# A change to a kernel

A Trainium2 kernel in Tile. Each change is traced through the code before it is run; then its result is given, and at the end why.

## The inputs

From the reference program:

~~~python
D_MODEL = 1024
BATCH = 1
SEQ = 1024
DEPTH = 1
DEC_BATCH = 1
DEC_SEQ = 256
PAST_LEN = 128
GRID_W = 64
GDN_HEADS = 4
GDN_DK = 128
GDN_DV = 128
CONV_K = 5
CHUNK = 64
ATT_HEADS = 4
ATT_KV_HEADS = 2
ATT_HD = 128
ATT_GROUP = ATT_HEADS // ATT_KV_HEADS
Q_BLOCK = 128
ROPE_THETA = 10000.0
D_FF = 4 * D_MODEL
EPS = 1e-6
GDN_QK = GDN_HEADS * GDN_DK
GDN_VW = GDN_HEADS * GDN_DV
GDN_CONV_W = 2 * GDN_QK + GDN_VW
ATT_Q = ATT_HEADS * ATT_HD
ATT_KV = ATT_KV_HEADS * ATT_HD
MIX_WIDTH = GDN_VW + ATT_Q
IN_SIZES = (GDN_CONV_W, GDN_VW, GDN_HEADS, GDN_HEADS, GDN_HEADS, GDN_HEADS, ATT_Q, ATT_KV, ATT_KV)
IN_WIDTH = sum(IN_SIZES)
kernel_name = "hybrid_bidir_gdn_axial_gqa_encoder"
_drawn_inputs = setup_inputs
def setup_inputs(seed: int = 0) -> dict:
    key = jax.random.key(seed)
    ks = jax.random.split(key, 20)
    f32 = jnp.float32
    def gain(k, shape):
        return 1.0 + 0.1 * jax.random.normal(k, shape, f32)
    dt = jnp.exp(jax.random.uniform(ks[6], (DEPTH, 2, GDN_HEADS), f32, math.log(0.001), math.log(0.1)))
    dt_bias = dt + jnp.log(-jnp.expm1(-dt))
    A_log = jnp.log(jax.random.uniform(ks[7], (DEPTH, 2, GDN_HEADS), f32, 1.0, 16.0))
    return {
        "x_prompt": jax.random.normal(ks[0], (BATCH, SEQ, D_MODEL), f32),
        "x_sample": jax.random.normal(ks[1], (DEC_BATCH, DEC_SEQ, D_MODEL), f32),
        "norm_mix_pre": gain(ks[2], (DEPTH, D_MODEL)),
        "w_in": jax.random.normal(ks[3], (DEPTH, D_MODEL, IN_WIDTH), f32) * D_MODEL ** -0.5,
        "conv_w": jax.random.normal(ks[4], (DEPTH, CONV_K, GDN_CONV_W), f32) * CONV_K ** -0.5,
        "A_log_f": A_log[:, 0],
        "A_log_b": A_log[:, 1],
        "dt_bias_f": dt_bias[:, 0],
        "dt_bias_b": dt_bias[:, 1],
        "gdn_norm_w": gain(ks[8], (DEPTH, GDN_DV)),
        "q_norm_w": gain(ks[9], (DEPTH, ATT_HD)),
        "k_norm_w": gain(ks[10], (DEPTH, ATT_HD)),
        "w_out": jax.random.normal(ks[11], (DEPTH, MIX_WIDTH, D_MODEL), f32) * MIX_WIDTH ** -0.5,
        "norm_mix_post": gain(ks[12], (DEPTH, D_MODEL)),
        "norm_mlp_pre": gain(ks[13], (DEPTH, D_MODEL)),
        "w_up": jax.random.normal(ks[14], (DEPTH, D_MODEL, D_FF), f32) * D_MODEL ** -0.5,
        "w_down": jax.random.normal(ks[15], (DEPTH, D_FF, D_MODEL), f32) * D_FF ** -0.5,
        "norm_mlp_post": gain(ks[16], (DEPTH, D_MODEL)),
    }
def setup_inputs(seed=0):
    import zlib
    import numpy as np
    out = dict(_drawn_inputs(seed))
    spreads = {}
    factors = {'q_norm_w': 3.855, 'k_norm_w': 3.766}
    for name, (base, spread) in spreads.items():
        noise = np.random.default_rng([zlib.crc32(name.encode()), seed]).standard_normal(out[name].shape)
        drawn = base * np.exp(spread * noise) if base else spread * noise
        out[name] = __import__('jax').numpy.asarray(drawn.astype(out[name].dtype))
    for name, factor in factors.items():
        out[name] = (out[name] * factor).astype(out[name].dtype)
    return out
~~~

## The kernel

This version passes the check below. Parts that the changes do not touch are left out, as marked.

~~~python
import math
from contextlib import ExitStack
import numpy as np
import concourse.bass as bass
import concourse.tile as tile
from concourse import mybir
F32 = mybir.dt.float32
F32R = mybir.dt.float32r
BF16 = mybir.dt.bfloat16
I32 = mybir.dt.int32
AF = mybir.ActivationFunctionType
ALU = mybir.AluOpType
AX = mybir.AxisListType
PSUM = bass.MemoryType.PSUM
DRAM = bass.MemoryType.DRAM
DM = 1024
NT = 10
TOK = 1280
NPR = 8
H = 4
KD = 8
FF = 4096
EPS = 1e-6
MAGIC = float(0x5F3759DF)
SEQS = ((0, 8), (8, 2))
Q = 2
LA = 15
VP = 2
NPB = 2
WI = 11
UT = 8
ORDER = (
    "K0 K0 K0 K0 E0 E0 E0 E0 K1 E0 K1 S0 K1 K1 L0 E1 E1 V0 V0 E1 E1 L0 E1 K2 K2 K2 K2 E2 E2 E2 V1 E2 E2 "
    "V1 S1 K3 S2 K3 K3 L1 L1 V2 K3 L2 V2 V3 V3 E3 L2 a0 a0 E3 E3 a4 E3 E3 a4 S3 L3 a5 L3 a5 a6 a6 a1 a1 "
    "a2 a2 a3 a3 a7 a7"
)
def consts():
    idx = np.arange(128)
    ident = np.eye(128, dtype=np.float32)
    lt = (idx[:, None] < idx[None, :]).astype(np.float32)
    le = (idx[:, None] <= idx[None, :]).astype(np.float32)
    cst = np.concatenate([ident, lt, lt.T, le, le.T], axis=1)
    t = np.arange(1024)
    inv = 10000.0 ** (-np.arange(32, dtype=np.float64) / 32)
    row = inv[:, None] * (t // 64)[None, :]
    col = inv[:, None] * (t % 64)[None, :]
    cos = np.concatenate([np.cos(row)] * 2 + [np.cos(col)] * 2)
    sin = np.concatenate([-np.sin(row), np.sin(row), -np.sin(col), np.sin(col)])
    rope = np.stack([cos, sin], axis=1).astype(np.float32)
    return np.ascontiguousarray(cst), np.ascontiguousarray(rope)
def build(ctx, tc, I, O):
    nc = tc.nc
    V, S, G, T, SP = nc.vector, nc.scalar, nc.gpsimd, nc.tensor, nc.sync
    def pool(name, bufs=1, side=None, space=None):
        kw = {}
        if side:
            kw["side"] = side
        if space is not None:
            kw["space"] = space
        return tc.tile_pool(name=name, bufs=bufs, **kw)
    def f32(ap):
        return ap.bitcast(F32)
    def split(hi, lo, src, heng=None, leng=None):
        (S.copy if heng is None else heng)(hi, src)
        (V if leng is None else leng).tensor_tensor(lo, src, f32(hi), ALU.subtract)
    def rsqrt(p, out, ss, n, inv_n, tag, x_out=None):
        x = x_out if x_out is not None else p.tile([128, n], F32, tag=f"{tag}x", name=f"{tag}x")
        xh = p.tile([128, n], F32, tag=f"{tag}h", name=f"{tag}h")
        y = p.tile([128, n], F32, tag=f"{tag}y", name=f"{tag}y")
        t = p.tile([128, n], F32, tag=f"{tag}t", name=f"{tag}t")
# ... lines 71 to 74 left out
        for i in range(3):
            if n == 1:
                V.scalar_tensor_tensor(t, y, xh, y, ALU.mult, ALU.mult)
            else:
                V.tensor_tensor(t, y, y, ALU.mult)
                V.tensor_tensor(t, t, xh, ALU.mult)
            V.scalar_tensor_tensor(out if i == 2 else y, t, 1.5, y, ALU.add, ALU.mult)
    const = ctx.enter_context(pool("const"))
    gcs = ExitStack()
    gc = gcs.enter_context(pool("gc", side="right"))
    ps = ctx.enter_context(pool("ps", space=PSUM))
    pst = ExitStack()
    ps2 = [pst.enter_context(pool("ps2", space=PSUM))]
    dr = ctx.enter_context(pool("dr", space=DRAM))
    eps = const.tile([128, 1], F32, name="eps")
    G.memset(eps, EPS)
    z_d = dr.tile([TOK, 512], F32, name="z_d")
    aqkv_d = [dr.tile([128, TOK], F32, name=f"aqkv{j}_d") for j in range(6)]
    arot_d = [dr.tile([128, TOK], F32, name=f"arot{j}_d") for j in range(8)]
    scale = 128.0 ** -0.5
    og_d = dr.tile([TOK, 512], F32, name="og_d")
    vis_d = [dr.tile([128, NT, 9, 128], F32, name=f"vis{h}_d") for h in range(H)]
    oT_d = dr.tile([128, NT, 4, 128], F32, name="oT_d")
    x1_d = dr.tile([TOK, DM], F32, name="x1_d")
    def mm_tile(name="mm"):
        return ps.tile([128, 512], F32, tag="mm", name=name, bufs=3)
    def b_tile(tag, bufs, own=None):
        def get(name=None):
            return (own or ps2[0]).tile([128, 512], F32, tag=tag, name=name or tag, bufs=bufs)
        return get
    tr_tile = b_tile("tr", 2, ps)
    tq_tile = b_tile("tq", 1)
    iv_tile = b_tile("iv", 1)
    at_tile = b_tile("at", 1)
    ch_tile = b_tile("ch", 2)
    po_tile = b_tile("po", 1)
    pd_tile = b_tile("pd", 3)
    def x_rows(t):
        return I["x_prompt"][t * 128:(t + 1) * 128] if t < NPR else I["x_sample"][(t - NPR) * 128:(t - NPR + 1) * 128]
    def y_rows(t):
        return O["y_prompt"][t * 128:(t + 1) * 128] if t < NPR else O["y_sample"][(t - NPR) * 128:(t - NPR + 1) * 128]
    tstack = ExitStack()
    tp_ = tstack.enter_context(pool("tp"))
    hstack = ExitStack()
    hp = hstack.enter_context(pool("hp"))
    h_hi = hp.tile([128, KD, TOK], F32R, name="h_hi")
    h_lo = hp.tile([128, KD, TOK], F32R, name="h_lo")
    gates = gc.tile([128, NT, 16], F32, name="gates")
# ... lines 123 to 126 left out
    def x_load(t):
        x = xs.tile([128, DM], F32, tag="x", name="x", bufs=3)
        SP.dma_start(out=x, in_=x_rows(t))
        return x
    x = x_load(0)
    ident = const.tile([128, 128], F32, name="ident")
    SP.dma_start(out=ident, in_=I["c_cst"][:, 0:128])
    wpre = xs.tile([128, DM], F32, name="wpre")
    SP.dma_start(out=wpre, in_=I["norm_mix_pre"].partition_broadcast(128))
    def to_T(p, xn, d_hi, d_lo, t):
        for g in range(2):
            tp = tr_tile("xt")
            for k in range(4):
                T.transpose(tp[:, k * 128:(k + 1) * 128], xn[:, (g * 4 + k) * 128:(g * 4 + k + 1) * 128], ident)
            src = tp.rearrange("p (k c) -> p k c", k=4)
            hi = d_hi[:, g * 4:g * 4 + 4, t * 128:(t + 1) * 128]
            lo = d_lo[:, g * 4:g * 4 + 4, t * 128:(t + 1) * 128]
            split(hi, lo, src)
    def x_proc(t, x):
        junk = xs.tile([128, DM], F32, tag="junk", name="junk", bufs=1)
        ss = xs.tile([128, 1], F32, tag="ss", name="ss", bufs=3)
        S.activation(junk, x, AF.Square, accum_out=ss)
        rs = xs.tile([128, 1], F32, tag="rs", name="rs", bufs=3)
        rsqrt(xs, rs, ss, 1, 1.0 / DM, "n0")
        xn = xs.tile([128, DM], F32, tag="xn", name="xn", bufs=2)
        V.scalar_tensor_tensor(xn, x, rs, wpre, ALU.mult, ALU.mult)
        to_T(xs, xn, h_hi, h_lo, t)
    w_in = I["w_in"]
    def load_block(segs):
        wts = []
        for k in range(KD):
            raw = xp.tile([128, 512], F32, tag="wraw", name="wraw", bufs=4)
# ... lines 159 to 162 left out
            whi = xp.tile([128, 512], F32R, tag="whi", name="whi", bufs=8)
            wlo = xp.tile([128, 512], F32R, tag="wlo", name="wlo", bufs=8)
# ... lines 165 to 167 left out
    def nat_mm(t, wts):
        tk = slice(t * 128, (t + 1) * 128)
        pm = mm_tile("pn")
        for k in range(KD):
            whi, wlo = wts[k]
            T.matmul(pm, lhsT=h_hi[:, k, tk], rhs=whi, start=(k == 0), stop=False)
            T.matmul(pm, lhsT=h_hi[:, k, tk], rhs=wlo, start=False, stop=False)
            T.matmul(pm, lhsT=h_lo[:, k, tk], rhs=whi, start=False, stop=(k == KD - 1))
        return pm
    def nat_z(t, wts):
        tk = slice(t * 128, (t + 1) * 128)
        pm = nat_mm(t, wts)
        th = xp.tile([128, 512], F32, tag="th", name="th", bufs=2)
        S.activation(th, pm, AF.Tanh, scale=0.5)
        zs = xp.tile([128, 4, 128], F32, tag="zs", name="zs", bufs=2)
        V.scalar_tensor_tensor(zs.rearrange("p a b -> p (a b)"), th, 1.0, pm, ALU.add, ALU.mult)
        G.tensor_tensor(zs, zs, gw[:, None, :].to_broadcast([128, 4, 128]), ALU.mult)
        SP.dma_start(out=z_d[tk], in_=zs.rearrange("p a b -> p (a b)"))
    x_proc(0, x)
    wz = load_block([(1536, 512)])
    gw = gc.tile([128, 128], F32, name="gw")
    SP.dma_start(out=gw, in_=I["gdn_norm_w"].partition_broadcast(128))
# ... lines 190 to 194 left out
    incl = gc.tile([128, 2, 128], F32, name="incl")
    SP.dma_start(out=incl, in_=I["c_cst"][:, 384:640].rearrange("p (a b) -> p a b", a=2))
    m_le, m_ge = incl[:, 0], incl[:, 1]
    strict = gc.tile([128, 2, 128], F32R, name="strict")
    G.dma_start(out=strict, in_=I["c_cst"][:, 128:384].rearrange("p (a b) -> p a b", a=2))
    r_lt, r_gt = strict[:, 0], strict[:, 1]
    m_lt, m_gt = f32(r_lt), f32(r_gt)
    identr = gc.tile([128, 128], F32R, name="identr")
    V.tensor_copy(identr, ident)
    nmask = gc.tile([128, 2, 128], F32R, name="nmask")
    V.tensor_scalar(nmask, f32(strict), -1e30, None, ALU.mult)
    ones1 = gc.tile([128, 1], F32, name="ones1")
    G.memset(ones1, 1.0)
    ssa = gc.tile([128, 6, NT], F32, name="ssa")
    rsa = const.tile([128, 6, NT], F32, name="rsa")
    nsa = const.tile([128, 4, NT], F32, name="nsa")
    nw = gc.tile([128, 2, 2], F32, name="nw")
    rows = xp.tile([60, 128], F32, name="rows")
    SP.dma_start(out=rows, in_=I["conv_w"].rearrange("k (c p) -> (k c) p", p=128))
    nrow = xp.tile([2, 2, 128], F32, name="nrow")
    for i, nm in enumerate(("q_norm_w", "k_norm_w")):
        SP.dma_start(out=nrow[i:i + 1, 0], in_=I[nm][None, :])
# ... lines 217 to 224 left out
    cw = gc.tile([128, 5, 12], F32, name="cw")
    V.tensor_scalar(cw.rearrange("p k c -> p (k c)"), pw[:, 0:60], 0.5, None, ALU.mult)
    gw_raw = xp.tile([128, KD, 16], F32, name="gw_raw")
    SP.dma_start(out=gw_raw, in_=w_in[:, 2048:2064].rearrange("(k p) c -> p k c", p=128))
    gw2 = xp.tile([128, KD, 32], F32R, name="gw2")
    split(gw2[:, :, 0:16], gw2[:, :, 16:32], gw_raw)
    for t0, n in ((0, 512), (512, 512), (1024, 256)):
# ... lines 232 to 236 left out
        gT = xp.tile([32, 512], F32, tag="gT", name="gT", bufs=2)
# ... lines 238 to 242 left out
        pv = pt[:, :m * 32].rearrange("p (j c) -> p j c", j=m)
        tmp = xp.tile([128, 4, 16], F32, tag="gtmp", name="gtmp", bufs=2)
# ... lines 245 to 251 left out
    ab = gt.tile([128, 2, 8], F32, name="ab")
    for i, nm in enumerate(("A_log_f", "A_log_b", "dt_bias_f", "dt_bias_b")):
        SP.dma_start(out=ab[:, i // 2, (i % 2) * 4:(i % 2) * 4 + 4], in_=I[nm].partition_broadcast(128))
    na = gt.tile([128, 8], F32, name="na")
    S.activation(na, ab[:, 0], AF.Exp)
    V.tensor_scalar(na, na, -1.0, None, ALU.mult)
    NG = NT * 8
    beta = gc.tile([128, NT, 8], F32, name="beta")
    gg = gt.tile([128, NT, 8], F32, name="gg")
    gtmp = gt.tile([128, 4, NT, 8], F32, name="gtmp2")
# ... lines 262 to 281 left out
    gr = gc.tile([128, 2, NT, 8], F32R, name="gr")
    split(gr[:, 0], gr[:, 1], gg)
    ones = gt.tile([128, 128], F32, name="ones")
    G.memset(ones, 1.0)
    cum = gc.tile([128, 3, NT, 8], F32, name="cum")
    pc = tr_tile("pc")[:, 0:240].rearrange("p (a t c) -> p a t c", a=3, t=NT)
    for d in range(2):
        gd = gg[:, :, 4 * d:4 * d + 4]
# ... lines 290 to 292 left out
    negc = gc.tile([128, NT, 8], F32, name="negc")
    V.tensor_scalar(negc, cum[:, 0], -1.0, None, ALU.mult)
    gts.close()
    gp = gst.enter_context(pool("gp", side="right"))
    rqa = gc.tile([128, H, NT], F32, name="rqa")
    sca = gc.tile([128, H, NT, 2], F32, name="sca")
    X64 = gp.tile([128, NT, 64], F32, name="X64")
    G.memset(X64, 0.0)
    def col(t):
        return slice(t * 128 + (2 if t >= NPR else 0), t * 128 + (2 if t >= NPR else 0) + 128)
    def proj_T(c, dst, segs):
        wts = []
        for g in range(2):
            raw = tp_.tile([128, 4, 128], F32, tag="wraw", name="wraw", bufs=2)
            SP.dma_start(out=raw, in_=w_in[g * 512:(g + 1) * 512, c:c + 128].rearrange("(k p) c -> p k c", p=128))
            whi = tp_.tile([128, 4, 128], F32R, tag="whi", name="whi", bufs=3)
            wlo = tp_.tile([128, 4, 128], F32R, tag="wlo", name="wlo", bufs=3)
            split(whi, wlo, raw)
            wts.append((whi, wlo))
        for t0, n, c0 in segs:
            pm = mm_tile("pt")
            for k in range(KD):
                whi, wlo = (w[:, k % 4] for w in wts[k // 4])
                T.matmul(pm[:, :n], lhsT=whi, rhs=h_hi[:, k, t0:t0 + n], start=(k == 0), stop=False)
                T.matmul(pm[:, :n], lhsT=whi, rhs=h_lo[:, k, t0:t0 + n], start=False, stop=False)
                T.matmul(pm[:, :n], lhsT=wlo, rhs=h_hi[:, k, t0:t0 + n], start=False, stop=(k == KD - 1))
            S.copy(dst[:, c0:c0 + n], pm[:, :n])
    def sum_sq(p, tp, n, ss):
        for j in range(n):
            junk = p.tile([128, 128], BF16, tag="gj", name="gj", bufs=1)
            S.activation(junk, tp[:, j * 128:(j + 1) * 128], AF.Square, accum_out=ss[:, j:j + 1])
    att = {}
    def att_proj(j):
        if not att:
            rope = gp.tile([128, 2, 1282], F32, tag="qk", name="rope", bufs=2)[:, :, 0:1024]
            SP.dma_start(out=rope, in_=I["c_rope"])
            att[0] = rope
        rope = att[0]
        c = (2064 + j * 128, 2576 + (j - 4) * 128, 2832 + (j - 6) * 128)[max(0, j - 2) // 2]
        raw = tp_.tile([128, TOK], F32, tag="cp", name="araw", bufs=2)
        proj_T(c, raw, ((0, 512, 0), (512, 512, 512), (1024, 256, 1024)))
        if j < 6:
            SP.dma_start(out=aqkv_d[j], in_=raw)
            xw = tp_.tile([128, TOK], F32, tag="cy", name="axw", bufs=1)
            for b in range(4):
                SP.dma_start(out=xw[b * 32:b * 32 + 32], in_=aqkv_d[j][(b ^ 1) * 32:(b ^ 1) * 32 + 32])
        yield
        for t0 in range(0, NT, 4):
            n = min(4, NT - t0)
            tp = at_tile("at")
            for i in range(n):
                T.transpose(tp[:, i * 128:(i + 1) * 128], raw[:, (t0 + i) * 128:(t0 + i + 1) * 128], ident)
            if j < 6:
                sum_sq(gp, tp, n, ssa[:, j, t0:t0 + n])
            else:
                cs = slice(t0 * 128, (t0 + n) * 128)
                vn = gp.tile([128, 512], F32, tag="kn", name="avn", bufs=3)[:, :n * 128]
                S.copy(vn, tp[:, :n * 128])
                SP.dma_start(out=arot_d[j][:, cs], in_=vn)
        if j >= 6:
            return
        rs = rsa[:, j]
        rsqrt(gp, rs, ssa[:, j], NT, 1.0 / 128, "na")
        w = nw[:, j // 4]
        for c0, n in ((0, 1024), (1024, 256)):
            cs = slice(c0, c0 + n)
            V.scalar_tensor_tensor(raw[:, cs], raw[:, cs], w[:, 0:1], rope[:, 0, :n], ALU.mult, ALU.mult)
            V.scalar_tensor_tensor(xw[:, cs], xw[:, cs], w[:, 1:2], rope[:, 1, :n], ALU.mult, ALU.mult)
        G.tensor_tensor(raw, raw, xw, ALU.add)
        if j >= 4:
            for t0 in range(0, NT, 4):
                n = min(4, NT - t0)
                pr = at_tile("prk")
                for i in range(n):
                    T.matmul(pr[:, i * 128:(i + 1) * 128], lhsT=rs[:, t0 + i:t0 + i + 1].to_broadcast([128, 128]), rhs=ident,
                             start=True, stop=True)
                cs = slice(t0 * 128, (t0 + n) * 128)
                V.tensor_tensor(raw[:, cs], raw[:, cs], pr[:, :n * 128], ALU.mult)
        else:
            V.tensor_scalar(rs, rs, scale, None, ALU.mult)
            V.tensor_scalar(nsa[:, j], rs, -1.0, None, ALU.mult)
        SP.dma_start(out=arot_d[j], in_=raw)
    def conv_proj(ct, dst):
        cp = tp_.tile([128, 1286], F32, tag="cp", name="cp", bufs=2)
        for c0 in (0, 1026, 1284):
            G.memset(cp[:, c0:c0 + 2], 0.0)
        proj_T(ct * 128, cp, ((0, 512, 2), (512, 512, 514), (1024, 256, 1028)))
        yield
        y = tp_.tile([128, 1282], F32, tag="cy", name="cy", bufs=1)
        S.activation(y, cp[:, 0:1282], AF.Copy, scale=cw[:, 0, ct:ct + 1])
        S.activation(dst, cp[:, 4:1286], AF.Copy, scale=cw[:, 4, ct:ct + 1])
        for i in range(1, 4):
            V.scalar_tensor_tensor(y, cp[:, i:i + 1282], cw[:, i, ct:ct + 1], y, ALU.mult, ALU.add)
        G.tensor_tensor(y, y, dst, ALU.add)
        S.activation(dst, y, AF.Tanh)
        V.scalar_tensor_tensor(dst, dst, 1.0, y, ALU.add, ALU.mult)
    qks, irks, Cs, Rms = {}, {}, {}, {}
    def gdn_qk(h):
        qk = gp.tile([128, 2, 1282], F32, tag="qk", name="qk", bufs=2)
        qks[h] = qk
        yield from conv_proj(4 + h, qk[:, 1])
        ssq = gp.tile([128, 2, NT], F32, tag="ssq", name="ssq", bufs=2)
        for t0 in range(0, NT, 4):
            n = min(4, NT - t0)
            tp = tq_tile("kt")
            for j in range(n):
                T.transpose(tp[:, j * 128:(j + 1) * 128], qk[:, 1, col(t0 + j)], ident)
            sum_sq(gp, tp, n, ssq[:, 1, t0:t0 + n])
            for d in range(2):
                kn = gp.tile([128, 4, 128], F32, tag="kn", name="kn", bufs=3)
                for j in range(n):
                    S.activation(kn[:, j], tp[:, j * 128:(j + 1) * 128], AF.Copy,
                                 scale=cum[:, 1, t0 + j, 4 * d + h:4 * d + h + 1])
                SP.dma_start(out=vis_d[h][:, t0:t0 + n, 6 - 4 * d], in_=kn[:, :n])
        yield
        yield from conv_proj(h, qk[:, 0])
        for t0 in range(0, NT, 4):
            n = min(4, NT - t0)
            tp = tq_tile("qt")
            for j in range(n):
                T.transpose(tp[:, j * 128:(j + 1) * 128], qk[:, 0, col(t0 + j)], ident)
            sum_sq(gp, tp, n, ssq[:, 0, t0:t0 + n])
        for a in range(2):
            SP.dma_start(out=vis_d[h][:, 0:NPR, 3 + a], in_=qk[:, a, 0:1024].rearrange("p (t c) -> p t c", c=128))
            SP.dma_start(out=vis_d[h][:, NPR:, 3 + a], in_=qk[:, a, 1026:1282].rearrange("p (t c) -> p t c", c=128))
        xq = gp.tile([128, 2, NT], F32, tag="xq", name="xq", bufs=2)
        rqk = gp.tile([128, 2, NT], F32, tag="rqk", name="rqk", bufs=2)
        fl = lambda a: a.rearrange("p c t -> p (c t)")
        rsqrt(gp, fl(rqk), fl(ssq), 2 * NT, 1.0, "ng", x_out=fl(xq))
        rq = rqa[:, h]
        V.tensor_scalar(rq, rqk[:, 0], 128.0 ** -0.5, None, ALU.mult)
        irk = gp.tile([128, NT], F32, tag="irk", name="irk", bufs=2)
        V.tensor_tensor(irk, xq[:, 1], rqk[:, 1], ALU.mult)
        rk2 = gp.tile([128, NT], F32, tag="rk2", name="rk2", bufs=2)
        V.tensor_tensor(rk2, rqk[:, 1], rqk[:, 1], ALU.mult)
        sc = sca[:, h]
        for d in range(2):
            V.tensor_tensor(sc[:, :, d], beta[:, :, 4 * d + h], rk2, ALU.mult)
        irks[h] = irk
    def gdn_v(h):
        vT = gp.tile([128, 1282], F32, tag="vT", name="vT", bufs=1)
        yield from conv_proj(8 + h, vT)
        irk = irks[h]
        for t0 in range(0, NT, 4):
            n = min(4, NT - t0)
            tp = tq_tile("vt")
            for j in range(n):
                T.transpose(tp[:, j * 128:(j + 1) * 128], vT[:, col(t0 + j)], ident)
            vn = gp.tile([128, 4, 128], F32, tag="kn", name="vn", bufs=3)
            for j in range(n):
                S.activation(vn[:, j], tp[:, j * 128:(j + 1) * 128], AF.Copy, scale=irk[:, t0 + j:t0 + j + 1])
            SP.dma_start(out=vis_d[h][:, t0:t0 + n, 5], in_=vn[:, :n])
    def gdn_e(h):
        qk, sc = qks[h], sca[:, h]
        C = gp.tile([128, NT, 2, 128], F32, tag="C", name="C", bufs=2)
        for t0, n in ((0, 2), (2, 2), (4, 2), (6, 2), (8, 2)):
            E = gp.tile([128, 2, 2, 128], F32, tag="E", name="E", bufs=2)
            pe = tr_tile("pe").rearrange("p (d j c) -> p d j c", d=2, j=2)
            for d in range(2):
                T.matmul(pe[:, d], lhsT=identr, rhs=nmask[:, 1 - d:2 - d].to_broadcast([128, 2, 128]), start=True, stop=False)
                R = gp.tile([128, 2, 2, 128], F32R, tag="ER", name="ER", bufs=1)
                (G if d == 0 else V).tensor_tensor(
                    R, incl[:, d][:, None, None, :].to_broadcast([128, 2, 2, 128]),
                    f32(gr[:, :, t0:t0 + 2, 4 * d + h])[:, :, :, None].to_broadcast([128, 2, 2, 128]), ALU.mult)
# ... lines 457 to 459 left out
            A = gp.tile([128, 2, 2, 128], F32, tag="A", name="A", bufs=1)
            for j in range(n):
                t = t0 + j
                pk = tr_tile("pk")
                T.matmul(pk[:, 0:256], lhsT=qk[:, 1, col(t)], rhs=qk[:, :, col(t)], start=True, stop=True)
                V.tensor_tensor(A[:, j], E[:, :, j], pk[:, None, 0:128].to_broadcast([128, 2, 128]), ALU.mult)
                for d in range(2):
                    V.scalar_tensor_tensor(C[:, t, d], pk[:, 128:256], sc[:, t, d:d + 1], E[:, d, j], ALU.mult, ALU.mult)
            SP.dma_start(out=vis_d[h][:, t0:t0 + n, 0], in_=A[:, :, 1])
            SP.dma_start(out=vis_d[h][:, t0:t0 + n, 7], in_=A[:, :, 0])
            if t0 < 8:
                yield
        Cs[h] = C
    def gdn_sub(h):
        C = Cs[h]
        Cc = gp.tile([128, 2, NT, 32], F32, tag="Cc", name="Cc", bufs=1)
        for b in range(4):
            bs = slice(32 * b, 32 * b + 32)
            S.mul(Cc[bs], C[bs, :, :, bs].rearrange("p t d c -> p d t c"), -1.0)
        Ct = gp.tile([128, NT, 32], F32, tag="Ct", name="Ct", bufs=1)
        V.transpose(Ct.rearrange("p t c -> p (t c)"), Cc[:, 0].rearrange("p t c -> p (t c)"))
        c_d = dr.tile([128, 2, NT, 32], F32, tag="c_d", name="c_d", bufs=2)
        SP.dma_start(out=c_d[:, 0], in_=Ct)
        SP.dma_start(out=c_d[:, 1], in_=Cc[:, 1])
        Rm = gp.tile([80, 32, 32], F32, tag="Rm", name="Rm", bufs=2)
        for b in range(4):
            SP.dma_start(out=Rm[20 * b:20 * b + 20], in_=c_d[32 * b:32 * b + 32].rearrange("j d t i -> (d t) j i"))
        G.memset(Rm.rearrange("p a b -> p (a b)")[:, 0:1024:33], 1.0)
        for p in range(31, 0, -1):
            n = 32 - p
            prod = gp.tile([80, 256], F32, tag="prod", name="prod", bufs=2)
            pv = prod[:, :p * n].rearrange("q (j c) -> q j c", j=p)
            V.tensor_tensor(pv, Rm[:, p, 0:p][:, :, None].to_broadcast([80, p, n]), Rm[:, p:p + 1, p:].to_broadcast([80, p, n]), ALU.mult)
            V.tensor_tensor(Rm[:, 0:p, p:], Rm[:, 0:p, p:], pv, ALU.add)
            G.memset(Rm[:, p, 0:p], 0.0)
        Rms[h] = Rm
        yield
    def gdn_lev(h):
        C, Rm = Cs[h], Rms[h]
        r_d = dr.tile([80, 32, 32], F32, tag="r_d", name="r_d", bufs=2)
        SP.dma_start(out=r_d, in_=Rm)
        Rc = gp.tile([128, 2, NT, 32], F32, tag="Rc", name="Rc", bufs=1)
        for b in range(4):
            bs = slice(32 * b, 32 * b + 32)
            SP.dma_start(out=Rc[bs].rearrange("j d t i -> j (d t) i"), in_=r_d[20 * b:20 * b + 20].rearrange("n j i -> j n i"))
        Rt = gp.tile([128, 2, NT, 32], F32, tag="Rt", name="Rt", bufs=1)
        fl4 = lambda a: a.rearrange("p d t c -> p (d t c)")
# ... lines 507 to 509 left out
        def blk(b, n=32):
            return slice(n * b, n * b + n)
        SD = (((0, 1), (2, 3)), ((1, 0), (3, 2)))
        ph = iv_tile("ph")[:, 0:320].rearrange("p (t c) -> p t c", t=NT)
        for t in range(NT):
            for d in range(2):
                for s, e in SD[d]:
                    T.matmul(ph[blk(e), t], lhsT=C[blk(s), t, d, blk(e)], rhs=Xc[d][blk(s), t], start=True, stop=True)
        Hs = gp.tile([128, NT, 32], F32, tag="Hs", name="Hs", bufs=1)
        S.copy(Hs, ph)
        py = iv_tile("py")[:, 0:320].rearrange("p (t c) -> p t c", t=NT)
        for t in range(NT):
            for d in range(2):
                for s, e in SD[d]:
                    T.matmul(py[blk(s), t], lhsT=Hs[blk(e), t], rhs=Yc[d][blk(e), t], start=True, stop=True)
        px = iv_tile("px")[:, 0:320].rearrange("p (t c) -> p t c", t=NT)
        for t in range(NT):
            for d in range(2):
# ... lines 528 to 539 left out
        H2 = gp.tile([128, NT, 64], F32, tag="H2", name="H2", bufs=1)
        for t0 in (0, 5):
# ... lines 542 to 547 left out
        for t0 in (0, 5):
# ... lines 549 to 555 left out
        SP.dma_start(out=vis_d[h][:, :, 1], in_=C[:, :, 1])
        SP.dma_start(out=vis_d[h][:, :, 8], in_=C[:, :, 0])
    FN = dict(K=gdn_qk, V=gdn_v, E=gdn_e, S=gdn_sub, L=gdn_lev, a=att_proj)
# ... lines 559 to 567 left out
    gp = gst.enter_context(pool("gs", side="right"))
    def vis_load(h, i, ts):
        both = []
        for d in range(2):
            vis = gp.tile([128, 6, 128], F32, tag="vis", name="vis", bufs=10)
            src = vis_d[h][:, ts[d], 3 - 3 * d:9 - 3 * d]
            for a, b in ((0, 6),) if i else ((2, 6),) if d == 0 else ((0, 3), (5, 6)):
                SP.dma_start(out=vis[:, a:b], in_=src[:, a:b])
            both.append(vis)
        return both
# ... lines 578 to 580 left out
    def load_rot(j, c0, n, hi, lo, leng):
        x = ap.tile([128, 512], F32, tag="ax", name="ax", bufs=3)[:, :n]
        SP.dma_start(out=x, in_=arot_d[j][:, c0:c0 + n])
        split(hi, lo, x, leng=leng)
    def load_k(kv):
        hi = ap.tile([128, TOK], F32R, tag="k_hi", name="k_hi", bufs=2)
        lo = ap.tile([128, TOK], F32R, tag="k_lo", name="k_lo", bufs=2)
        for c0, n in ((0, 512), (512, 512), (1024, 256)):
            load_rot(4 + kv, c0, n, hi[:, c0:c0 + n], lo[:, c0:c0 + n], V)
        return hi, lo
    def load_v(kv):
        hi = ap.tile([128, NT, 128], F32R, tag="v_hi", name="v_hi", bufs=2)
        lo = ap.tile([128, NT, 128], F32R, tag="v_lo", name="v_lo", bufs=2)
        fl = lambda a: a.rearrange("p t c -> p (t c)")
        for c0, n in ((0, 512), (512, 512), (1024, 256)):
            load_rot(6 + kv, c0, n, fl(hi)[:, c0:c0 + n], fl(lo)[:, c0:c0 + n], V)
        return hi, lo
    def s_tile():
        return ps.tile([128, 512], F32, tag="mm", name="ps_s", bufs=3)
    def p_slots():
        while True:
            for tag, n in (("wraw", 2), ("whi", 3), ("wlo", 3)):
                for _ in range(n):
                    yield tp_.tile([128, 512], F32, tag=tag, name="P", bufs=n)
            for _ in range(NPB):
                yield ap.tile([128, 512], F32, tag="P", name="P", bufs=NPB)
            for tag, n in (("cp", 2), ("cy", 1)):
                for _ in range(n):
                    x = tp_.tile([128, 2, 512], F32, tag=tag, name="P", bufs=n)
                    yield x[:, 0]
                    yield x[:, 1]
    P_slots = p_slots()
    def att_S(k, qc, j, t0, n, q0, q):
# ... lines 614 to 618 left out
        mx = ap.tile([128, 2], F32, tag="mx", name="mx", bufs=4)
        sm = ap.tile([128, 2], F32, tag="sm", name="sm", bufs=4)
# ... lines 621 to 641 left out
    def att_PV(v, t0, n, c, Ps, po):
        v_hi, v_lo = v
        w = len(Ps) * 128
        tp = tr_tile("ptr")
        for i, Pt in enumerate(Ps):
            T.transpose(tp[:, i * 128:(i + 1) * 128], Pt[c // 4][:, c % 4 * 128:c % 4 * 128 + 128], ident)
        p_hi = ap.tile([128, 512], F32R, tag="p_hi", name="p_hi", bufs=3)
        p_lo = ap.tile([128, 512], F32R, tag="p_lo", name="p_lo", bufs=3)
        split(p_hi[:, :w], p_lo[:, :w], tp[:, :w])
        T.matmul(po[:, :w], lhsT=v_hi[:, t0 + c], rhs=p_hi[:, :w], start=(c == 0), stop=False)
        T.matmul(po[:, :w], lhsT=v_hi[:, t0 + c], rhs=p_lo[:, :w], start=False, stop=False)
        T.matmul(po[:, :w], lhsT=v_lo[:, t0 + c], rhs=p_hi[:, :w], start=False, stop=(c == n - 1))
    groups = [(kv, g, t0, n, q0) for kv in range(2) for g in range(2) for t0, n in SEQS for q0 in range(t0, t0 + n, 4)]
    NGR = len(groups)
    ks, vs_, qcs, pend = {}, {}, {}, {}
    def load_q(i):
        kv, g, t0, n, q0 = groups[i]
        w = min(4, n) * 128
        hi = ap.tile([128, 512], F32R, tag="q_hi", name="q_hi", bufs=3)
        lo = ap.tile([128, 512], F32R, tag="q_lo", name="q_lo", bufs=3)
        load_rot(2 * kv + g, q0 * 128, w, hi[:, :w], lo[:, :w], G)
        qcs[i] = (hi, lo)
    def all_S():
        for i, (kv, g, t0, n, q0) in enumerate(groups):
            pend[i] = []
            for q in range(q0, q0 + min(4, n)):
                pend[i].append(att_S(ks[kv], qcs[i], 2 * kv + g, t0, n, q0, q))
                yield
    stream = all_S()
    def open_S(i):
        return sum(len(x) for j, p in pend.items() if j >= i for x in p)
    def need_S(i):
        while i < NGR and len(pend.get(i, ())) < min(4, groups[i][3]):
            next(stream)
# ... lines 676 to 682 left out
    oa = gp.tile([128, NT, H, 128], F32, name="oa")
    seen = {}
    state = {}
    def step(h, q, i, ts, n):
# ... lines 687 to 695 left out
        if i:
# ... lines 697 to 701 left out
            o1 = gp.tile([128, 2, 128], F32, tag="o1", name="o1", bufs=3)
            for d in range(2):
                hd = 4 * d + h
                r = gp.tile([128, 128], F32, tag="r", name="r", bufs=4)
# ... lines 706 to 711 left out
        vt = gp.tile([128, 2, 128], F32, tag="vt", name="vt", bufs=3)
# ... lines 713 to 715 left out
        if not last:
            for d in range(2):
                T.matmul(p3[:, d], lhsT=vs[d][2], rhs=vt[:, d], start=True, stop=True)
            Sn = gp.tile([128, 2, 128], F32, tag="St", name="St", bufs=10)
# ... lines 720 to 741 left out
    def finish(ts):
        zt = gp.tile([128, 2, H, 128], F32, tag="zt", name="zt", bufs=2)
        so = gp.tile([128, 2, H], F32, tag="so", name="so", bufs=2)
        for i, t in enumerate(ts):
            SP.dma_start(out=zt[:, i], in_=z_d[t * 128:(t + 1) * 128].rearrange("p (h c) -> p h c", h=H))
            for h in range(H):
                junk = gp.tile([128, 128], BF16, tag="gj", name="gj", bufs=1)
                S.activation(junk, oa[:, t, h], AF.Square, scale=rqa[:, h, t:t + 1], accum_out=so[:, i, h:h + 1])
        ro = gp.tile([128, 2, H], F32, tag="ro", name="ro", bufs=2)
# ... lines 751 to 758 left out
        for q, (t0, n) in enumerate(SEQS):
# ... lines 760 to 770 left out
    wraw = [wo.tile([128, DM], F32, tag="wo_lo", name=f"wo_raw{k}", bufs=KD + 1) for k in range(KD)]
    for k in range(KD):
        SP.dma_start(out=wraw[k], in_=I["w_out"][k * 128:(k + 1) * 128])
    def convert_w():
        for k in range(KD):
            whi = wo.tile([128, DM], F32R, name=f"wo_hi{k}")
            wlo = wo.tile([128, DM], F32R, tag="wo_lo", name=f"wo_lo{k}", bufs=KD + 1)
            split(whi, wlo, wraw[k])
            wts.append((whi, wlo))
            yield
    wcv = convert_w()
    def out_prep(t):
        tk = slice(t * 128, (t + 1) * 128)
        o_hi = wo.tile([128, 8, 128], F32R, tag="o_hi", name="o_hi", bufs=2)
        o_lo = wo.tile([128, 8, 128], F32R, tag="o_lo", name="o_lo", bufs=2)
        og = wo.tile([128, 512], F32, tag="og", name="og", bufs=1)
        SP.dma_start(out=og, in_=og_d[tk])
        tp = ch_tile("otr")
# ... lines 789 to 791 left out
        oa_t = wo.tile([128, 4, 128], F32, tag="oat", name="oa_t", bufs=1)
        SP.dma_start(out=oa_t, in_=oT_d[:, t])
        split(o_hi[:, 4:8], o_lo[:, 4:8], oa_t)
        return o_hi, o_lo
    wpo = wo.tile([128, DM], F32, name="wpo")
    SP.dma_start(out=wpo, in_=I["norm_mix_post"].partition_broadcast(128))
    def out_mm(t, o_hi, o_lo, p):
        ss = p.tile([128, 3], F32, tag="ss", name="ss", bufs=2)
        mix = p.tile([128, DM], F32, tag="mix", name="mix", bufs=1 if p is wo else 2)
# ... lines 801 to 812 left out
    for i, (kv, g, t0, n, q0) in enumerate(groups):
# ... lines 814 to 831 left out
        ot = ap.tile([128, 512], F32, tag="ot", name="ot", bufs=2)
        S.copy(ot[:, :w], po[:, :w])
        SP.dma_start(out=oT_d[:, q0:q0 + nq, kv * 2 + g], in_=ot[:, :w].rearrange("p (t c) -> p t c", t=nq))
# ... lines 835 to 839 left out
    HT = NT // 2
    HW = HT * 128
    SW = HW // 2
    NP = FF // 256
    ma = ctx.enter_context(pool("ma"))
    u0 = ctx.enter_context(pool("u0"))
    def place(p, i):
        return p, f"p{i}"
    def p_tile5(slot, shape=(4, SW), name="m", dt=F32):
        return slot[0].tile([128, *shape], dt, tag=slot[1], name=name, bufs=1)
    UP = ((0, 0), (1, 1), (4, 5), (5, 6), (3, 4), (6, 2), (2, 3))
# ... lines 851 to 857 left out
    wpm = pp.tile([128, DM], F32, name="wpm")
    SP.dma_start(out=wpm, in_=I["norm_mlp_pre"].partition_broadcast(128))
    def rsqrt_dm(p, ss):
        r = p.tile([128, 4], F32, tag="rsq", name="rsq", bufs=2)
        S.activation(r[:, 0:1], ss, AF.Sqrt, scale=1.0 / DM, bias=eps)
        V.tensor_scalar(r[:, 1:2], ss, -0.5 / DM, -0.5 * EPS, ALU.mult, ALU.add)
        yield
        V.reciprocal(r[:, 0:1], r[:, 0:1])
        V.scalar_tensor_tensor(r[:, 2:3], r[:, 0:1], r[:, 1:2], r[:, 0:1], ALU.mult, ALU.mult)
        V.scalar_tensor_tensor(r[:, 3:4], r[:, 2:3], 1.5, r[:, 0:1], ALU.add, ALU.mult)
        return r[:, 3:4]
    def run(g):
        try:
            while True:
                next(g)
        except StopIteration as e:
            return e.value
    def x_tile(t):
        x = pp.tile([128, DM], F32, tag="x", name="x", bufs=1)
        SP.dma_start(out=x, in_=x_rows(t))
        return x
    def out_norm(t, x, ss, mix):
        tk = slice(t * 128, (t + 1) * 128)
        V.tensor_tensor(ss[:, 0:1], ss[:, 0:1], ss[:, 1:2], ALU.add)
        rs = yield from rsqrt_dm(pp, ss[:, 0:1])
        V.scalar_tensor_tensor(x, mix, rs, x, ALU.mult, ALU.add)
        SP.dma_start(out=x1_d[tk], in_=x)
        S.activation(mix, x, AF.Square, accum_out=ss[:, 2:3])
        yield
        rs = yield from rsqrt_dm(pp, ss[:, 2:3])
        V.scalar_tensor_tensor(mix, x, rs, wpm, ALU.mult, ALU.mult)
    def halves(t):
        c0 = t % HT * 128
        for i in range(2):
            lo, n = max(c0, i * SW), min(c0 + 128, i * SW + SW) - max(c0, i * SW)
            if n > 0:
                yield i, slice(lo - i * SW, lo - i * SW + n), slice(lo - c0, lo - c0 + n)
# ... lines 895 to 914 left out
    def prep_m(j, i, leng=None):
        mh[j, i] = p_tile5(h_slot[j, i], name="mh", dt=F32R)
        ml[j, i] = p_tile5(mspare[0], name="ml", dt=F32R)
        split(mh[j, i], ml[j, i], mc[j, i], leng=leng)
        mtag[j, i], mspare[0] = mspare[0], m_slot[j, i]
    NF = 6
    PASSES = [*((p, (0,)) for p in range(NF)), *((p, (0, 1)) for p in range(NF, NP)), *((p, (1,)) for p in range(NF))]
    raws = {}
    def up_raw(n):
        p = PASSES[n][0]
        raws[n] = (u1 if n % 2 else u0).tile([128, KD, 256], F32, tag="uraw", name="uraw", bufs=1)
        SP.dma_start(out=raws[n], in_=I["w_up"][:, p * 256:(p + 1) * 256].rearrange("(k p) c -> p k c", p=128))
    NM = 6
# ... lines 928 to 969 left out
    def p_tile():
        nprod[0] += 1
        return (pd_tile, pd_tile, pd_tile, mm_tile, mm_tile, mm_tile, tr_tile, tr_tile)[(nprod[0] - 1) % 8]("pd")
    r_d = [dr.tile([128, NP, HW], F32, name=f"r{j}_d") for j in range(7)]
    a21_d = dr.tile([128, Q, HW], F32, name="a21_d")
    seq = [(n, i) for n in range(len(PASSES)) for i in range(7)]
    ua = {}
    def up_sums(n):
        a11, a12, a21, a22 = (raws[n][:, k:k + 4, f:f + 128] for f in (0, 128) for k in (0, 4))
        s = [uw.tile([128, 4, 128], F32, tag=f"us{x}", name="us", bufs=1) for x in range(4)]
        ua[n] = [a11, a12, a22, *s]
        eng = V if PASSES[n][1] != (0, 1) else G
        eng.tensor_tensor(s[0], a21, a22, ALU.add)
        eng.tensor_tensor(s[1], s[0], a11, ALU.subtract)
        eng.tensor_tensor(s[2], a11, a21, ALU.subtract)
        eng.tensor_tensor(s[3], a12, s[1], ALU.subtract)
    def up_w(n, i):
        if n not in ua:
            up_sums(n)
        hi = uw.tile([128, 4, 128], F32R, tag="uhi", name="uhi", bufs=3)
        lo = uw.tile([128, 4, 128], F32R, tag="ulo", name="ulo", bufs=3)
        split(hi, lo, ua[n][UP[i][0]])
        return hi, lo
    def up_mm(w, b, i):
        pm = p_tile()[:, :SW]
        for k in range(4):
            T.matmul(pm, lhsT=w[0][:, k], rhs=mh[b, i][:, k], start=(k == 0), stop=False)
            T.matmul(pm, lhsT=w[1][:, k], rhs=mh[b, i][:, k], start=False, stop=False)
            T.matmul(pm, lhsT=w[0][:, k], rhs=ml[b, i][:, k], start=False, stop=(k == 3))
        return pm
    def u_tile(tag):
        return ur.tile([128, SW], F32, tag=tag, name=tag, bufs=2)
    def relu2(x):
        S.activation(x, x, AF.Relu)
        S.activation(x, x, AF.Square)
# ... lines 1005 to 1007 left out
        def out(j, x):
            SP.dma_start(out=r_d[j][:, p, h * SW:h * SW + SW], in_=x)
# ... lines 1010 to 1048 left out
    DN = ((0, "b11", ((1, 1), (0, 0))), (1, "b21", ((0, 0),)), (5, "t3", ((1, 1), (0, 1))), (6, "b22", ((0, 1),)),
          (3, "t1", ((1, 1), (1, 0))), (2, "t4", ((1, 0),)), (4, "t2", ((1, 1),)))
    NC = NP // Q
    PART = [NP - Q - Q * n for n in range(NC)]
    NS = 7 * (NC - 1)
    slots = {}
    def ring(name, n, shape, dt=F32):
        return p_tile5(slots[name][n % len(slots[name])], shape, name, dt)
# ... lines 1057 to 1078 left out
    def r_src(n, s):
        return r_d[DN[s % 7][0]][:, PART[n]:PART[n] + Q]
    def down_r(s):
        fr[s] = ring("fr", s, (Q, HW))
        SP.dma_start(out=fr[s], in_=r_src(s // 7, s))
    def w_split(n, name, hi):
        raw, slot = db[n].pop(name)
        lo = p_tile5(db[n]["spare"], (Q, 512), "dl", F32R)
        split(hi, lo, raw, leng=G)
        db[n]["spare"] = slot
        return hi, lo
    def down_prep(s):
        n, i = divmod(s, 7)
        fo[s] = hi, lo = ring("fhi", s, (Q, HW), F32R), ring("flo", s, (Q, HW), F32R)
        S.copy(hi, fr[s])
        if i % 2:
            G.tensor_tensor(lo, fr[s], f32(hi), ALU.subtract)
        dw[s] = w_split(n, DN[i][1], ring("dhi", s, (Q, 512), F32R))
        yield
        if i % 2 == 0:
            V.tensor_tensor(lo, fr[s], f32(hi), ALU.subtract)
        del fr[s]
    def half(t, d):
        return acc[t][:, d * 512:(d + 1) * 512]
    seen_acc = set()
    def prod(r, w, c, targets):
        pm = p_tile()
        tk = slice(c * 128, c * 128 + 128)
# ... lines 1107 to 1163 left out
    acc = [ac.tile([128, DM], F32, name=f"acc{t}") for t in range(NT)]
    lrow, lwt, lraw = {}, {}, {}
    lslots = []
    def last_row(x):
        src = a21_d if x == (1, 0) else r_d[{(0, 0): 0, (0, 1): 1, (1, 1): 2}[x]][:, :Q]
        raw = (u0, u1)[len(lrow) % 2].tile([128, Q, HW], F32, tag="uraw", name="lr", bufs=1)
        SP.dma_start(out=raw, in_=src)
        lrow[x] = hi, lo = [p_tile5(lslots.pop(0), (Q, HW), "lrow", F32R) for _ in range(2)]
        split(hi, lo, raw)
    def last_w(x):
        raw, slot = lraw[x]
        lwt[x] = hi, lo = [p_tile5(lslots.pop(0), (Q, 512), "lwt", F32R) for _ in range(2)]
        split(hi, lo, raw, leng=G)
        lslots.append(slot)
# ... lines 1178 to 1207 left out
    SP.dma_start(out=wpf, in_=I["norm_mlp_post"].partition_broadcast(128))
    def rows_of(c, h):
        for g in range(2):
            lo, hi = max(c * 128, g * SW), min(c * 128 + 128, g * SW + SW)
            if hi > lo:
                t0 = g * HW + h * SW + lo - g * SW
                yield slice(lo - c * 128, hi - c * 128), t0, t0 + hi - lo
    def y_out(t0, t1, cs):
        return O["y_prompt"][t0:t1, cs] if t1 <= NPR * 128 else O["y_sample"][t0 - NPR * 128:t1 - NPR * 128, cs]
    def x1_tiles(c):
        x = (u1, u0)[c % 2].tile([128, 2, DM], F32, tag="uraw", name="x1", bufs=1)
        for h in range(2):
            for rs, t0, t1 in rows_of(c, h):
                SP.dma_start(out=x[rs, h], in_=x1_d[t0:t1])
        return x
    def fix(c):
        G.tensor_tensor(half(c, 1), half(c + HT, 1), half(c, 1), ALU.subtract)
        G.tensor_tensor(half(c + HT, 0), half(c + HT, 1), half(c + HT, 0), ALU.subtract)
    def rest(c, h, ss):
        t = c + h * HT
        last = (c, h) == (HT - 1, 1)
        r = ac.tile([128, 4], F32, tag="rsq", name="rsq", bufs=3)
# ... lines 1230 to 1250 left out
    for c in range(HT):
        tk = slice(c * 128, c * 128 + 128)
        for h in range(2):
            ss = ac.tile([128, 2], F32, tag="ss", name="ss", bufs=3)
# ... lines 1255 to 1273 left out
_INS = [
# ... lines 1275 to 1277 left out
_OUTS = {"y_prompt": (1024, DM), "y_sample": (256, DM)}
def kernel(**inputs):
# ... lines 1280 to 1282 left out
    arrays, I, O = {}, {}, {}
    cst, rope = consts()
    host = {k: np.ascontiguousarray(inputs[k][0]) for k in _INS}
    host["c_cst"], host["c_rope"] = cst, rope
    for name, a in host.items():
        arrays[f"in_{name}"] = a
        I[name] = nc.dram_tensor(f"in_{name}", a.shape, F32, kind="ExternalInput").ap()
    for name, shape in _OUTS.items():
        O[name] = nc.dram_tensor(f"out_{name}", shape, F32, kind="ExternalOutput").ap()
# ... lines 1292 to 1297 left out
~~~

## The check

Each version is built for the chip and then run in the instruction-level simulator with its race detector on. The run must end, and the outputs must be finite and agree with the reference within bounds. A version can fail by a data race, a semaphore race, a deadlock, NaN or inf, wrong values, a read of memory that it has not written, or a refusal by the build. The simulator fills memory that was never written with NaN and refuses most reads of bytes that still belong to an earlier tile. Tile gives a tile its slot at its first write; tiles of one tag take their slots in the order in which the code first writes them, while other ready work may be reordered; a deadlock over slots is found when the kernel is built. The race detector takes semaphore waits and drains, with what follows from them, as order. Queue order serves between TensorE's matmuls and transposes, except in the row-tile case below; on another engine it does not order a compute instruction's write after an earlier compute instruction's read, whatever the distance. It also counts as data races, when nothing orders them, two engines on one PSUM bank and 32-partition quadrant, reads included; two matmuls from different row tiles of one tiling mode into one bank and quadrant; and two Pool instructions in which different Q7 cores both read or both write the same 16 partitions, the cores being counted from each operand's start partition. A wait on an engine's compute instruction covers its earlier compute instructions. Most reads of SBUF or PSUM bytes last written under another tensor's name are refused, padding included.

## Change 1, to the kernel above

~~~diff
--- before.py
+++ after.py
@@ -30,9 +30,9 @@
 WI = 11
 UT = 8
 ORDER = (
-    "K0 K0 K0 K0 E0 E0 E0 E0 K1 E0 K1 S0 K1 K1 L0 E1 E1 V0 V0 E1 E1 L0 E1 K2 K2 K2 K2 E2 E2 E2 V1 E2 E2 "
-    "V1 S1 K3 S2 K3 K3 L1 L1 V2 K3 L2 V2 V3 V3 E3 L2 a0 a0 E3 E3 a4 E3 E3 a4 S3 L3 a5 L3 a5 a6 a6 a1 a1 "
-    "a2 a2 a3 a3 a7 a7"
+    "K0 K0 K0 V0 K0 K0 V0 E0 K1 E0 V0 E0 E0 K1 E0 K1 a6 K1 K1 a6 E1 a7 E1 E1 a7 E1 E1 V1 S0 K2 S0 V1 S0 K2 S0 V1 S0 K2 "
+    "S0 K2 S0 K2 S0 K3 L0 L0 K3 L1 L1 E2 V2 E2 K3 E2 K3 E2 V2 K3 E2 V2 V3 E3 E3 V3 E3 a4 E3 V3 E3 a4 S1 a5 S1 a5 S1 a0 "
+    "S1 S1 a0 S1 a1 S1 S1 a1 L2 L2 a2 L3 L3 a2 a3 a3"
 )
 def consts():
     idx = np.arange(128)
@@ -103,9 +103,7 @@
             return (own or ps2[0]).tile([128, 512], F32, tag=tag, name=name or tag, bufs=bufs)
         return get
     tr_tile = b_tile("tr", 2, ps)
-    tq_tile = b_tile("tq", 1)
-    iv_tile = b_tile("iv", 1)
-    at_tile = b_tile("at", 1)
+    tq_tile = iv_tile = at_tile = b_tile("fx", 3)
     ch_tile = b_tile("ch", 2)
     po_tile = b_tile("po", 1)
     pd_tile = b_tile("pd", 3)
@@ -323,11 +321,11 @@
             S.activation(junk, tp[:, j * 128:(j + 1) * 128], AF.Square, accum_out=ss[:, j:j + 1])
     att = {}
     def att_proj(j):
-        if not att:
+        if not att and j < 6:
             rope = gp.tile([128, 2, 1282], F32, tag="qk", name="rope", bufs=2)[:, :, 0:1024]
             SP.dma_start(out=rope, in_=I["c_rope"])
             att[0] = rope
-        rope = att[0]
+        rope = att.get(0)
         c = (2064 + j * 128, 2576 + (j - 4) * 128, 2832 + (j - 6) * 128)[max(0, j - 2) // 2]
         raw = tp_.tile([128, TOK], F32, tag="cp", name="araw", bufs=2)
         proj_T(c, raw, ((0, 512, 0), (512, 512, 512), (1024, 256, 1024)))
@@ -390,7 +388,12 @@
     def gdn_qk(h):
         qk = gp.tile([128, 2, 1282], F32, tag="qk", name="qk", bufs=2)
         qks[h] = qk
-        yield from conv_proj(4 + h, qk[:, 1])
+        pk_, pq_ = conv_proj(4 + h, qk[:, 1]), conv_proj(h, qk[:, 0])
+        next(pk_)
+        yield
+        next(pq_)
+        next(pk_, None)
+        yield
         ssq = gp.tile([128, 2, NT], F32, tag="ssq", name="ssq", bufs=2)
         for t0 in range(0, NT, 4):
             n = min(4, NT - t0)
@@ -405,7 +408,8 @@
                                  scale=cum[:, 1, t0 + j, 4 * d + h:4 * d + h + 1])
                 SP.dma_start(out=vis_d[h][:, t0:t0 + n, 6 - 4 * d], in_=kn[:, :n])
         yield
-        yield from conv_proj(h, qk[:, 0])
+        next(pq_, None)
+        yield
         for t0 in range(0, NT, 4):
             n = min(4, NT - t0)
             tp = tq_tile("qt")
@@ -432,6 +436,7 @@
     def gdn_v(h):
         vT = gp.tile([128, 1282], F32, tag="vT", name="vT", bufs=1)
         yield from conv_proj(8 + h, vT)
+        yield
         irk = irks[h]
         for t0 in range(0, NT, 4):
             n = min(4, NT - t0)
@@ -450,17 +455,22 @@
             pe = tr_tile("pe").rearrange("p (d j c) -> p d j c", d=2, j=2)
             for d in range(2):
                 T.matmul(pe[:, d], lhsT=identr, rhs=nmask[:, 1 - d:2 - d].to_broadcast([128, 2, 128]), start=True, stop=False)
-                R = gp.tile([128, 2, 2, 128], F32R, tag="ER", name="ER", bufs=1)
-                (G if d == 0 else V).tensor_tensor(
-                    R, incl[:, d][:, None, None, :].to_broadcast([128, 2, 2, 128]),
-                    f32(gr[:, :, t0:t0 + 2, 4 * d + h])[:, :, :, None].to_broadcast([128, 2, 2, 128]), ALU.mult)
+                R = gp.tile([128, 2, 2, 128], F32R, tag="ER", name="ER", bufs=2)
+                gd = f32(gr[:, :, t0:t0 + 2, 4 * d + h])
+                if d == 0:
+                    for i in range(2):
+                        for j in range(2):
+                            S.activation(R[:, i, j], incl[:, d], AF.Copy, scale=gd[:, i, j:j + 1])
+                else:
+                    V.tensor_tensor(R, incl[:, d][:, None, None, :].to_broadcast([128, 2, 2, 128]),
+                                    gd[:, :, :, None].to_broadcast([128, 2, 2, 128]), ALU.mult)
                 for i in range(2):
                     T.matmul(pe[:, d], lhsT=(r_gt, r_lt)[d], rhs=R[:, i], start=False, stop=(i == 1))
             S.activation(E, pe, AF.Exp)
             A = gp.tile([128, 2, 2, 128], F32, tag="A", name="A", bufs=1)
             for j in range(n):
                 t = t0 + j
-                pk = tr_tile("pk")
+                pk = tq_tile("pk")
                 T.matmul(pk[:, 0:256], lhsT=qk[:, 1, col(t)], rhs=qk[:, :, col(t)], start=True, stop=True)
                 V.tensor_tensor(A[:, j], E[:, :, j], pk[:, None, 0:128].to_broadcast([128, 2, 128]), ALU.mult)
                 for d in range(2):
@@ -470,30 +480,35 @@
             if t0 < 8:
                 yield
         Cs[h] = C
-    def gdn_sub(h):
-        C = Cs[h]
-        Cc = gp.tile([128, 2, NT, 32], F32, tag="Cc", name="Cc", bufs=1)
-        for b in range(4):
-            bs = slice(32 * b, 32 * b + 32)
-            S.mul(Cc[bs], C[bs, :, :, bs].rearrange("p t d c -> p d t c"), -1.0)
-        Ct = gp.tile([128, NT, 32], F32, tag="Ct", name="Ct", bufs=1)
-        V.transpose(Ct.rearrange("p t c -> p (t c)"), Cc[:, 0].rearrange("p t c -> p (t c)"))
-        c_d = dr.tile([128, 2, NT, 32], F32, tag="c_d", name="c_d", bufs=2)
-        SP.dma_start(out=c_d[:, 0], in_=Ct)
-        SP.dma_start(out=c_d[:, 1], in_=Cc[:, 1])
-        Rm = gp.tile([80, 32, 32], F32, tag="Rm", name="Rm", bufs=2)
-        for b in range(4):
-            SP.dma_start(out=Rm[20 * b:20 * b + 20], in_=c_d[32 * b:32 * b + 32].rearrange("j d t i -> (d t) j i"))
-        G.memset(Rm.rearrange("p a b -> p (a b)")[:, 0:1024:33], 1.0)
+    def gdn_sub(pair):
+        Rm = gp.tile([80, 2, 32, 32], F32, tag="Rm", name="Rm", bufs=1)
+        for i in range(2):
+            h = 2 * pair + i
+            C = Cs[h]
+            Cc = gp.tile([128, 2, NT, 32], F32, tag="Cc", name="Cc", bufs=1)
+            for b in range(4):
+                bs = slice(32 * b, 32 * b + 32)
+                S.mul(Cc[bs], C[bs, :, :, bs].rearrange("p t d c -> p d t c"), -1.0)
+            Ct = gp.tile([128, NT, 32], F32, tag="Ct", name="Ct", bufs=1)
+            V.transpose(Ct.rearrange("p t c -> p (t c)"), Cc[:, 0].rearrange("p t c -> p (t c)"))
+            c_d = dr.tile([128, 2, NT, 32], F32, tag="c_d", name="c_d", bufs=2)
+            SP.dma_start(out=c_d[:, 0], in_=Ct)
+            SP.dma_start(out=c_d[:, 1], in_=Cc[:, 1])
+            for b in range(4):
+                SP.dma_start(out=Rm[20 * b:20 * b + 20, i], in_=c_d[32 * b:32 * b + 32].rearrange("j d t i -> (d t) j i"))
+            Rms[h] = Rm[:, i]
+        G.memset(Rm.rearrange("p h a b -> p h (a b)")[:, :, 0:1024:33], 1.0)
+        yield
         for p in range(31, 0, -1):
             n = 32 - p
-            prod = gp.tile([80, 256], F32, tag="prod", name="prod", bufs=2)
-            pv = prod[:, :p * n].rearrange("q (j c) -> q j c", j=p)
-            V.tensor_tensor(pv, Rm[:, p, 0:p][:, :, None].to_broadcast([80, p, n]), Rm[:, p:p + 1, p:].to_broadcast([80, p, n]), ALU.mult)
-            V.tensor_tensor(Rm[:, 0:p, p:], Rm[:, 0:p, p:], pv, ALU.add)
-            G.memset(Rm[:, p, 0:p], 0.0)
-        Rms[h] = Rm
-        yield
+            prod = gp.tile([80, 2, 256], F32, tag="prod", name="prod", bufs=1)
+            pv = prod[:, :, :p * n].rearrange("q h (j c) -> q h j c", j=p)
+            V.tensor_tensor(pv, Rm[:, :, p, 0:p][:, :, :, None].to_broadcast([80, 2, p, n]),
+                            Rm[:, :, p:p + 1, p:].to_broadcast([80, 2, p, n]), ALU.mult)
+            V.tensor_tensor(Rm[:, :, 0:p, p:], Rm[:, :, 0:p, p:], pv, ALU.add)
+            G.memset(Rm[:, :, p, 0:p], 0.0)
+            if p % 5 == 0:
+                yield
     def gdn_lev(h):
         C, Rm = Cs[h], Rms[h]
         r_d = dr.tile([80, 32, 32], F32, tag="r_d", name="r_d", bufs=2)
~~~

### Trace

1. The diff, in order.
- ORDER: new token sequence; S now has tokens S0 and S1 only.
- PSUM: `tq`, `iv`, `at` (1 bank each) become one tag `fx`, bufs=3.
- `att_proj`: rope is loaded only for j < 6, otherwise `att.get(0)`.
- `gdn_qk`: two conv generators interleaved, touching tags `cp`, `cy`, `qk`.
- `gdn_v`: one more yield.
- `gdn_e`: tag `ER` bufs 1 to 2; the d=0 mask product moves from Pool to four ScalarE Copies; `pk` moves from `tr` to `fx`.
- `gdn_sub`: two heads per call, `Rm` [80,2,32,32] bufs=1, `prod` [80,2,256] bufs=1, seven yields.

2. Does ORDER exhaust every generator?
- K: four yields, so five steps; K0, K1, K2 and K3 each appear 5 times.
- V: two yields, three steps; each appears 3 times.
- E: yields for t0 = 0, 2, 4, 6, so five steps; each appears 5 times.
- S: one yield plus p = 30, 25, 20, 15, 10, 5, so eight steps. S0 has 5 on the first line and 3 on the second; S1 has 3 and then 5.
- Each a appears twice for one yield. Each L appears twice, as in the old ORDER; part of its body and the driver are left out.
The counts agree.

3. Are the dictionaries filled before they are read?
- The third V0 reads `irks[0]`; K0's fifth step comes before it. The third V1, V2 and V3 likewise follow the fifth K1, K2 and K3.
- S0 reads `Cs[0]` and `Cs[1]`; the fifth E1 precedes it. S1 follows the fifth E3.
- L0 and L1 follow the eighth S0. L2 and L3 follow the eighth S1. `Rms[h] = Rm[:, i]` is set early, but no L runs until its S is done.
- E reads `sca[:, h]`, written in K's last step; every first E follows it.
Closed.

4. `cp` has two slots. Can three be live in code order, so that a first write waits on a later reader?
- K0.1 takes one. K0.2 takes the second (`next(pq_)`), and `next(pk_, None)` frees the first. V0.1 makes two again, K0.4 frees one, V0.2 frees the other.
- K1.2 leaves its q tile; a6.1 makes two; K1.4 and a6.2 free them.
- V1.1 plus K2.1 make two; V1.2 frees one before K2.2 takes another.
- K3's q tile plus V2.1 make two; K3.4 and V2.2 free them.
- V3 ends its conv before a4.1, and the later a's run one at a time.
The maximum is two. `cy` (one slot) is held across a yield only by a's with j < 6; from a4.1 to a4.2 only E3 and V3.3 run, and later only S or L, and none of them takes `cy`. No cycle.

5. Other rotating tags.
- `qk`, two slots: K2's first write follows E0, K3's follows E1, and rope's (at a4) follows the last E2. Rope is read as `rope[:, 0, :n]`, n at most 1024, all written by the DMA.
- For a6 and a7 rope is None; `if j >= 6: return` comes before its first use, and `xw` is not needed there either.
- `C`, two slots: E2 starts after L1 ends, so C0 and C1 are released.
- `Rm`, one slot: S1 starts after L0 and L1 have read it.
- `vT`: V2.3 precedes V3.2. `irk`: K2.5 follows V0.3, K3.5 follows V1.3.

6. PSUM. `mm` 3 + `tr` 2 + `fx` 3 = 8 banks, as before. Could a rotated `fx` bank meet two row tiles in one quadrant? The old tile's readers on ScalarE or VectorE wait for its matmuls, and the next tile's write waits for those readers. Within `ph`, quadrant 1 comes only from row tile 0, quadrant 0 from 1, 3 from 2, 2 from 3. `pk` writes columns 0:256 and reads only those. The `iv` users had one slot before, so no more than one needs to be held at once.

7. Does `pe` keep its accumulation? The Trainium skill's PSUM page says a `first_mm` clears the bits of the whole bank in the quadrants written, so the d=1 start must not run between d=0's start and its adds. In code all three d=0 matmuls precede it, all on TensorE into one tensor and bank, where queue order is kept. Two `ER` slots let the second R be produced earlier; they do not change matmul order.

8. Are the ScalarE copies right? `gd` is [128,2,2]; `gd[:, i, j:j+1]` is [128,1], and ACTIVATE takes a per-partition scale. `R[:, i, j]` = `incl[:, d]` times the scalar, the same as the old product. The four writes (i, j in 0..1) cover all of R before either matmul. The mask is 0 or 1 and `gr` is already F32R, so rounding to F32R loses nothing.

9. `gdn_sub` values.
- First trip p=31, n=1: p*n = 31. Middle p=16, n=16: 256, exactly the prod row. Last p=1, n=31: 31.
- Both operands broadcast to [80,2,p,n], three free dims, the same rank as the retained VectorE product over [128,2,2,128].
- Diagonal memset: step 33 over 1024 gives 32 elements per head, after the DMAs that fill all 80 rows of both heads.
- Each p multiplies row p, adds to rows 0..p-1, then zeroes `Rm[:, :, p, 0:p]`: per head the old recurrence.
- The next product reads row p-1, columns from p-1 on, which the add just wrote, so its wait on that add also protects the reused `prod` slot. The Pool memset must follow VectorE's reads of row p, a tracked tile dependency; all Pool operands start at partition 0.

10. Staging in `gdn_sub`: the second head's `Cc` and `Ct` reuse single slots, waiting for the first head's transpose and DMAs, none of which needs the second. `c_d` comes from the DRAM pool `dr`, one tile per head. `gdn_lev` copies `Rm[:, i]`, a [80,32,32] view, to `r_d`, shape for shape.

11. Space. `Rm`: 2 x 4096 before, 8192 now. `prod`: 2 x 1024 before, 2048 now. `ER`: +2048 bytes. A sum of visible tiles, rounded to 32 bytes: `hp` 81920; `tp` 16384 + 10304 + 5152 = 31840; `gc` about 8032; `const` about 960. `gp`: X64 2560, qk 20544, kn 6144, gj 256, vT 5152, C 20480, E 4096, ER 4096, A 2048, Cc 2560, Ct 1280, Rm 8192, prod 2048, Rc 2560, Rt 2560, Hs 1280, H2 2560, small ones about 1376, in all about 89792. Total about 212544, against about 212,800. It fits by a few hundred bytes, if the omitted lines allocate nothing more in these pools; those lines cannot settle it here.

12. Weighing. Dependencies, slot orders, shapes and values all close. The riskiest new access is the paired in-place update of `Rm` with a single `prod`; it is closed by the next product reading what `V.tensor_tensor(Rm[:, :, 0:p, p:], ...)` wrote. The remaining doubt is the narrow SBUF margin, a build refusal if it were exceeded. The forecast is a pass.

Verdict before the run: it passes the check (chance of passing: 80 in 100).

### Result

The version passed the check. It also gave the right result on a Trainium2 chip.

## Why change 1 passed

A near version deadlocked:

~~~text
DeadlockException: Deadlock detected!
Tile cp_3563 (needed by I-3564, InstMemset from kernel.py::376) is waiting for a slot of tag 'cp' (without tag= or offset=, a tile's tag is its name) of pool 'tp' (bufs=2); all of that tag's slots are held by cp_2965, cp_3323.
Tile qk_2964 (needed by I-3419, InstActivation from kernel.py::381) is waiting for a slot of tag 'qk' (without tag= or offset=, a tile's tag is its name) of pool 'gp' (bufs=2); all of that tag's slots are held by qk_2467, rope_1897.
[cut]
~~~

From that version to this one (the hunks that bear on the fault; one other is left out):

~~~diff
--- before.py
+++ after.py
@@ -322,9 +322,9 @@
     att = {}
     def att_proj(j):
-        if not att:
+        if not att and j < 6:
             rope = gp.tile([128, 2, 1282], F32, tag="qk", name="rope", bufs=2)[:, :, 0:1024]
             SP.dma_start(out=rope, in_=I["c_rope"])
             att[0] = rope
-        rope = att[0]
+        rope = att.get(0)
         c = (2064 + j * 128, 2576 + (j - 4) * 128, 2832 + (j - 6) * 128)[max(0, j - 2) // 2]
         raw = tp_.tile([128, TOK], F32, tag="cp", name="araw", bufs=2)
~~~

The change could most easily have broken at the two `qk` slots. ORDER now runs a6 and a7 before K2, and a tile keeps its slot until its last reader. Rope is read by every `att_proj` with j < 6, so its slot stays held until a3. The line that keeps this right is `if not att and j < 6:`. Rope then first takes a slot at a4, after the fifth E2, beside K3's `qk` and with no `qk` left to come.

The near version has `if not att:`, so a6 loads rope into the slot that E0 freed. K2 takes the other. K3's second step writes its `qk` before any E2, and the message shows that write, `qk_2964` at I-3419, waiting on `qk_2467` and `rope_1897`. K2's `qk` is freed only by E2. The blocked activation reads one of K3's `cp` tiles, and the conv that reads the other must also write that `qk`, so both `cp` slots stay held and `cp_3563`, likely V2's, waits.

The closing leg is cut from the message. Likely the `pk` tiles of E2's third step queue in `fx` behind K3's `kt`, which needs the blocked `qk`. The deciding rule is the check's: a slot is given at first write, and tiles of one tag are first written in code order.

The trace in hindsight. Step 5 decided it: "rope's (at a4) follows the last E2", together with K3's write following E1. Step 4 recounts correctly at no more than two live `cp` tiles.

Step 9 is false in one place: "columns from p-1 on, which the add just wrote". The add writes `Rm[:, :, 0:p, p:]`, so only columns p to 31; column p-1 is not written by it. The overlap on columns p to 31 still orders the reuse of `prod`.

Step 11's sum of 212544 bytes recounts, against about 212,800, a few hundred spare; it rested on left-out lines, and the successful build settles that doubt. Step 2 left L's body and the driver unseen; the pass settles those too. Step 12 named `Rm` and `prod` as the riskiest access, while the near failure lay in `qk`.

To carry over. When a reordering moves the first call of a function that lazily allocates a long-lived tile in a shared tag, find where that tile now takes its slot and count the tag's live tiles until its last reader.
